# A change to a kernel

A Trainium2 kernel in raw Bass. Each change is traced through the code before it is run; then its result is given, and at the end why.

## The inputs

From the reference program:

~~~python
D_MODEL = 1024
BATCH = 1
SEQ = 256
DEPTH = 2
N_MIXERS = 2
N_A_LAYERS = (DEPTH + 1) // 2
N_B_LAYERS = DEPTH // 2
GLA_HEADS = 4
GLA_DK = (D_MODEL // 2) // GLA_HEADS
GLA_DV = D_MODEL // GLA_HEADS
GLA_GATE_RANK = 16
GLA_GATE_NORM = 16.0
GLA_CHUNK = 64
GLA_QK = GLA_HEADS * GLA_DK
GLA_V = GLA_HEADS * GLA_DV
GLA_IN = 2 * GLA_QK + 2 * GLA_V + 2 * GLA_GATE_RANK
DIFF_HEADS = 8
DIFF_DH = D_MODEL // DIFF_HEADS // 2
DIFF_QK = DIFF_HEADS * 2 * DIFF_DH
DIFF_V = DIFF_HEADS * 2 * DIFF_DH
DIFF_IN = 2 * DIFF_QK + DIFF_V
Q_BLOCK = 128
REL_BUCKETS = 32
REL_MAX_DIST = 128
D_FF = 2816
EPS = 1e-6
DEPTH_2 = 1
CTX_LEN = 256
GRID_W = 64
ATT_HEADS = 8
ATT_KV_HEADS = 2
ATT_GROUP = ATT_HEADS // ATT_KV_HEADS
ATT_HEAD_DIM = 64
WINDOW = 128
ATT_BLOCK = 128
ROPE_BASE = 10000.0
ROPE_AXIS_DIM = ATT_HEAD_DIM // 2
ML_HEADS = 4
ML_V_DIM = 128
ML_QK_DIM = 64
ML_CHUNK = 64
ML_CONV = 3
ATT_WIDTH = ATT_HEADS * ATT_HEAD_DIM
ATT_KV_WIDTH = ATT_KV_HEADS * ATT_HEAD_DIM
def setup_inputs(seed=0):
    out = dict(first_inputs(seed))
    for name, value in second_inputs(seed + 1).items():
        if name != "x":
            out[name + "_2"] = value
    return out
def setup_inputs(seed=0):
    import zlib
    import numpy as np
    out = dict(_drawn_inputs(seed))
    spreads = {}
    factors = {'gla_o_norm_g': 4.17,
     'diff_qk_norm_g': 4.176,
     'diff_subln_g': 6.499,
     'g_pre_mix_2': 5.955,
     'attn_sink_2': 8.0,
     'g_mlstm_out_2': 36.857,
     'g_post_mix_2': 18.347,
     'g_pre_ffn_2': 10.892,
     'g_post_ffn_2': 19.326}
    for name, (base, spread) in spreads.items():
        noise = np.random.default_rng([zlib.crc32(name.encode()), seed]).standard_normal(out[name].shape)
        drawn = base * np.exp(spread * noise) if base else spread * noise
        out[name] = __import__('jax').numpy.asarray(drawn.astype(out[name].dtype))
    for name, factor in factors.items():
        out[name] = (out[name] * factor).astype(out[name].dtype)
    return out
~~~

## The kernel

This version passes the check below. Parts that the changes do not touch are left out, as marked.

~~~python
from contextlib import ExitStack
import numpy as np
import concourse.bass as bass
from concourse import mybir
F32 = mybir.dt.float32
F32R = mybir.dt.float32r
U8 = mybir.dt.uint8
ALU = mybir.AluOpType
ACT = mybir.ActivationFunctionType
AX = mybir.AxisListType
P = 128
S = 256
D = 1024
KT = D // P
TT = S // P
FF = 2816
EPS = 1e-6
UC = 256
# ... lines 19 to 40 left out
def build_blocks(nc, A, C, out, stages=ALL_STAGES, scratch=None):
# ... lines 42 to 51 left out
    with ctx:
        def sb(name, shape, dt=F32):
            return ctx.enter_context(nc.sbuf_tensor(name, shape, dt))
        sems = {}
        def sem(name):
            if name not in sems:
                sems[name] = ctx.enter_context(nc.semaphore(name))
            return sems[name]
# ... lines 60 to 94 left out
        bank = [ctx.enter_context(nc.psum_tensor(f"bank{n}", [P, 512], F32)) for n in range(4)]
# ... lines 96 to 107 left out
        def split_hi(eng, u):
# ... lines 109 to 112 left out
            eng.activation(w_hi[:, slot, :], w_raw[:, slot, :], ACT.Copy).then_inc(sem("unit_hi"), 1)
        def split_lo(eng, u):
            slot = u % RING
            eng.wait_ge(sem("unit_hi"), u + 1)
            eng.tensor_tensor(w_lo[:, slot, :], w_raw[:, slot, :], w_hi[:, slot, :].bitcast(F32),
                              ALU.subtract).then_inc(sem("unit_split"), 1)
# ... lines 119 to 125 left out
        def split_next_lo(eng, name):
            if next_stage(name):
                split_lo(eng, base[next_stage(name)])
# ... lines 129 to 184 left out
        def norm_place(k):
            return bank[k // 2][:, (k % 2) * S:(k % 2 + 1) * S]
        def norm_vector(dve, n, h0, tok, g, mod=None, x=None, c0=0, unit=None):
            for t in range(TT):
                if t == 1 and unit is not None:
                    split_lo(dve, unit)
# ... lines 191 to 215 left out
        def norm_squares(eng, x, name=None, c0=0):
# ... lines 217 to 221 left out
        def norm_scalar(eng, n, h0, tok, g, mod=None):
            m = mods_before(n)
            for k in range(KT):
                if mod is None:
                    if k % 2 == 0:
                        eng.wait_ge(sem("norm_transposed"), 4 * n + k // 2 + 1)
                    eng.activation(h_hi[:, k, tok:tok + S], norm_place(k), ACT.Copy, scale=g(k))\
                        .then_inc(sem("h_hi_ready"), 1)
                else:
                    eng.wait_ge(sem("h_full_ready"), m * KT + k + 1)
                    eng.activation(h_hi[:, k, tok:tok + S], h_full[:, k, :], ACT.Copy)\
# ... lines 233 to 242 left out
        def keep_warm(pe, count):
            for _ in range(count):
                pe.matmul(bank[3][:, 0:P], ident[:, :], ident[:, :], start=True, stop=True)
# ... lines 246 to 256 left out
        GATE, UP, DOWN = bank[0], bank[1], acc
# ... lines 258 to 301 left out
        def ffn_scalar(eng, name):
            steps = index_ffn[name] * NI
            stage_norm_scalar(eng, name)
            for i in range(NI):
# ... lines 306 to 320 left out
                eng.activation(act_pair(name, i)[0], act_tiles, ACT.Copy).then_inc(sem("act_hi_ready"), 1)
# ... lines 322 to 330 left out
        def ffn_vector(eng, name):
            steps = index_ffn[name] * NI
            stage_norm_vector(eng, name)
            for i in range(NI):
                split_lo(eng, ffn_unit(name, i + 1, "gate") if i < NI - 1 else ffn_unit(name, i, "down"))
# ... lines 336 to 340 left out
                if i < NI - 1:
                    split_lo(eng, ffn_unit(name, i + 1, "up"))
# ... lines 343 to 345 left out
                if i < NI - 1:
                    split_lo(eng, ffn_unit(name, i, "down"))
                if ada_units(name, i):
                    ada_vector(eng, name, i)
                for j in range(ada_units(name, i + 1)):
                    split_lo(eng, ffn_unit(name, i + 1, "ada") + j)
# ... lines 352 to 439 left out
        def gla_scalar(eng, name):
            u = base[name]
            stage_norm_scalar(eng, name)
            def unit(n):
                if n + 3 < N_GLA_IN + 4:
                    split_hi(eng, u + n + 3)
                eng.wait_ge(sem("unit_used"), gla_unit_done(n))
                b = bank[n % 2]
                if n == 0:
                    eng.activation(gla_lr[0:32, :], b[96:128, 0:S], ACT.Copy).then_inc(sem("gla_copied"), 1)
                elif n < 5:
                    dst = (gla_q if n < 3 else gla_k)[:, 2 * ((n - 1) % 2):2 * ((n - 1) % 2) + 2, :]
                    eng.activation(dst.rearrange("p h t -> p (h t)"), b[:, :], ACT.Copy,
                                   scale=(GDK ** -0.5 if n < 3 else 1.0)).then_inc(sem("gla_copied"), 1)
                else:
                    dst = gla_g if n < 9 else gla_v
                    c = ((n - 5) % 4) * UC
                    eng.activation(dst[:, :, c:c + UC], b[:, :].rearrange("p (t c) -> p t c", t=TT),
                                   ACT.Silu if n < 9 else ACT.Copy).then_inc(sem("gla_copied"), 1)
            split_hi(eng, u + 2)
            unit(0)
            unit(1)
# ... lines 462 to 467 left out
            unit(2)
# ... lines 469 to 474 left out
            unit(3)
            unit(4)
# ... lines 477 to 484 left out
            for s in range(1, GLA_STEPS, 2):
                for n in range(s + 1, min(s + 3, GLA_STEPS)):
                    decay(n)
                unit(5 + s // 2)
# ... lines 489 to 495 left out
        def gla_vector(eng, name):
# ... lines 497 to 505 left out
            split_lo(eng, u + 2)
            split_lo(eng, u + 3)
# ... lines 508 to 514 left out
            split_lo(eng, u + 4)
            split_lo(eng, u + 5)
# ... lines 517 to 526 left out
            split_lo(eng, u + 6)
# ... lines 528 to 531 left out
            split_lo(eng, u + 7)
# ... lines 533 to 546 left out
            for t in range(TT):
                eng.tensor_copy(gla_s[:, t, t, :], bank[2 + t][:, :]).then_inc(sem("gla_kept"), 1)
            for s in range(GLA_STEPS):
# ... lines 550 to 563 left out
                if s % 2:
                    split_lo(eng, u + 8 + s // 2)
# ... lines 566 to 578 left out
            split_lo(eng, u + N_GLA_IN + 3)
# ... lines 580 to 626 left out
        def mixer_transpose(pe, name, src, ready):
            ready()
            for b in range(4):
                for k in range(2):
                    for t in range(TT):
                        kk = 2 * b + k
                        last = pe.transpose(bank[b][:, k * S + t * P:k * S + (t + 1) * P],
                                            src[:, t, kk * P:(kk + 1) * P], ident[:, :])
                last.then_inc(sem("mixer_transposed"), 1)
        def mixer_split_scalar(eng, name, scale_of=None):
            h0 = h_ready_before(name) + (16 if name == "mix" else 8)
            for b in range(4):
                eng.wait_ge(sem("mixer_transposed"), 4 * mixers_before(name) + b + 1)
                scale = scale_of(b) if scale_of else 1.0
                eng.activation(h_hi[:, 2 * b:2 * b + 2, S:2 * S], bank[b][:, :].rearrange("p (k t) -> p k t", k=2),
                               ACT.Copy, scale=scale).then_inc(sem("h_hi_ready"), 2)
        def mixer_split_vector(eng, name, scale_of=None):
            h0 = h_ready_before(name) + (16 if name == "mix" else 8)
            for b in range(4):
                eng.wait_ge(sem("h_hi_ready"), h0 + 2 * b + 2)
                scale = scale_of(b) if scale_of else 1.0
                eng.scalar_tensor_tensor(h_lo[:, 2 * b:2 * b + 2, S:2 * S],
                                         bank[b][:, :].rearrange("p (k t) -> p k t", k=2), scale,
# ... lines 650 to 657 left out
        def gla_tensor(pe, name):
# ... lines 659 to 661 left out
            def unit(n):
                if n >= 2:
                    pe.wait_ge(sem("gla_copied"), n - 1)
                b = bank[n % 2]
                if n == 0:
                    last = transposed_columns(pe, u, [b[:, 0:S]], S, S, h_wait=h0)
                elif n < 5:
                    last = transposed_columns(pe, u + n, [b[:, 0:S], b[:, S:2 * S]], S, S)
                else:
                    last = natural_columns(pe, u + n, [b[:, 0:UC], b[:, UC:2 * UC]], S)
                last.then_inc(sem("unit_used"), 1)
            unit(0)
            unit(1)
            pe.wait_ge(sem("gla_copied"), 1)
            pe.wait_ge(sem("small_loaded"), small_value())
            for z in range(8):
                d, h = z // 4, z % 4
                last = pe.matmul(acc_bank[z // 2][:, (z % 2) * S:(z % 2 + 1) * S],
                                 gla_w2[0:32, d, h * GDK:(h + 1) * GDK], gla_lr[0:32, :], start=True, stop=True)
                if z % 2:
                    last.then_inc(sem("gla_logits"), 1)
            for n in range(2, 5):
                unit(n)
            pe.wait_ge(sem("gla_copied"), 5)
            for t in range(TT):
                for h in range(GH):
                    c = slice(t * P, (t + 1) * P)
                    last = pe.matmul(bank[2 + t][:, h * P:(h + 1) * P], gla_k[:, h, c], gla_q[:, h, c],
                                     start=True, stop=True)
            last.then_inc(sem("gla_own"), 1)
            pe.wait_ge(sem("gla_min"), 8)
            for s in range(GLA_STEPS):
                m, backwards, _, _ = gla_level(s)
                pe.wait_ge(sem("gla_weighted"), s + 1)
                if s >= 2:
                    pe.wait_ge(sem("gla_kept"), 2 * s)
                w = gla_u[:, s % 2, :].rearrange("p (h t i) -> p h t i", h=GH, t=TT)
                if m < P:
                    pairs = [(0, 0), (1, 1)]
                else:
                    pairs = [(1, 0)] if backwards else [(0, 1)]
                for n, (j, i) in enumerate(pairs):
                    for h in range(GH):
                        last = pe.matmul(acc_bank[2 * (s % 2) + n][:, h * P:(h + 1) * P], w[:, h, j, :], w[:, h, i, :],
                                         start=True, stop=True)
                last.then_inc(sem("gla_scores"), 1)
                if s % 2:
                    unit(5 + s // 2)
            pe.wait_ge(sem("gla_copied"), N_GLA_IN)
            pe.wait_ge(sem("gla_kept"), 2 * GLA_STEPS + 2)
            for i in range(TT):
                for h in range(GH):
                    for j in range(TT):
                        last = pe.matmul(acc[:, i, h * GDV:(h + 1) * GDV], gla_s[:, j, i, h * P:(h + 1) * P],
                                         gla_v[:, j, h * GDV:(h + 1) * GDV], start=j == 0, stop=j == 1)
                last.then_inc(sem("gla_out"), 1)
            mixer_transpose(pe, name, gla_o, lambda: pe.wait_ge(sem("gla_normed"), 2 * GH))
            mixer_project(pe, name, u + N_GLA_IN)
        N_DIFF_IN = 12
        STRIP_COPIES = 16
        diff_e = region(0, 2, 2, 2 * S)
        diff_qkv = region(2048, N_DIFF_IN, TT, UC)
        diff_p = region(2048, 2, 2 * S)
        diff_pt = region(3072, 2, 2 * S)
        diff_o = region(4096, TT, D)
        diff_sq = region(8192, 8 * TT * UC)
        diff_q = region(8192, DH, S)
        diff_k = region(10240, DH, S)
        diff_osq = region(8192, TT * D)
        diff_bias = region(12288, DH, TT, S)
        diff_lv = region(16384, 4, DDH)
        diff_dot = region(16640, 2)
        diff_neg_lam = region(16642, 1)
        diff_qg = region(16643, 1)
        diff_og = region(16644, 1)
        diff_max = region(16648, DH, 4)
        diff_sum = region(16680, DH, 4)
        diff_inv = region(16712, DH, 4)
        diff_junk = region(16768, 2, DDH)
        bucket_in = region(12930, 2 * S)
        table_in = region(13442, DH)
        strip_out = region(17920, 2 * S)
        def diff_sync(sp, name):
            u = base[name]
            w = A["diff_w_in"][0].rearrange("(k p) c -> p k c", p=P)
            for j in range(N_DIFF_IN):
                load_unit(sp, u + j, w[:, :, j * UC:(j + 1) * UC])
            wo = A["diff_w_out"][0].rearrange("(n k p) c -> p n k c", p=P, k=2)
            for n in range(4):
                load_unit(sp, u + N_DIFF_IN + n, wo[:, n])
        def diff_scalar(eng, name):
            u = base[name]
            stage_norm_scalar(eng, name)
            split_hi(eng, u + 2)
# ... lines 756 to 771 stand in the diff
                eng.wait_ge(sem("diff_transposed"), hp + 1)
                eng.wait_ge(sem("diff_gains"), 2)
                eng.activation(diff_q[:, 2 * hp:2 * hp + 2, :].rearrange("p h t -> p (h t)"), acc_bank[hp], ACT.Copy,
                               scale=diff_qg[:, :]).then_inc(sem("diff_q_ready"), 1)
            def exps(h):
                eng.wait_ge(sem("diff_max_ready"), h + 1)
                for n in range(4):
                    c, t = n // 2, n % 2
                    e = diff_e[:, h % 2, c, t * S:(t + 1) * S]
                    eng.activation(e, e, ACT.Exp, bias=diff_max[:, h, n:n + 1], accum_out=diff_sum[:, h, n:n + 1])\
                        .then_inc(sem("diff_exps"), 1)
            exps(0)
            for h in range(DH):
                if h + 1 < DH:
                    exps(h + 1)
                eng.wait_ge(sem("diff_p_transposed"), h + 1)
# ... lines 788 to 793 stand in the diff
                    .then_inc(sem("diff_o_squared"), 1)
            mixer_split_scalar(eng, name, lambda b: diff_og[:, :])
            split_hi(eng, u + N_DIFF_IN + 3)
            split_next_hi(eng, name)
        def flat_qkv():
            return diff_qkv[:, :, :, :].rearrange("p a t c -> p (a t c)")
        def diff_vector(eng, name):
            u = base[name]
            stage_norm_vector(eng, name)
            split_lo(eng, u + 2)
            eng.wait_ge(sem("diff_loaded"), 16)
            for n in range(2):
                eng.scalar_tensor_tensor(diff_junk[:, n, :], diff_lv[:, 2 * n, :], 1.0, diff_lv[:, 2 * n + 1, :], ALU.mult,
                                         ALU.mult, accum_out=diff_dot[:, n:n + 1]).then_inc(sem("diff_dots"), 1)
            eng.tensor_scalar(diff_qg[:, :], cols[:, COL_QG:COL_QG + 1], DDH ** -0.5, None, ALU.mult)\
# ... lines 809 to 815 stand in the diff
                eng.wait_ge(sem("diff_squared"), t + 1)
                c = slice(t * 4 * TT * UC, (t + 1) * 4 * TT * UC)
# ... lines 818 to 829 stand in the diff
            for hp in range(4):
                eng.wait_ge(sem("diff_transposed"), 5 + hp)
                eng.tensor_scalar(diff_k[:, 2 * hp:2 * hp + 2, :].rearrange("p h t -> p (h t)"), bank[hp][:, :],
                                  cols[:, COL_KG:COL_KG + 1], None, ALU.mult).then_inc(sem("diff_k_ready"), 1)
            eng.wait_ge(sem("bias_loaded"), 16 * TT * P // STRIP_COPIES)
            def logits(h):
                eng.wait_ge(sem("diff_scores"), h + 1)
                for n in range(4):
                    c, t = n // 2, n % 2
                    eng.tensor_tensor_reduce(out=diff_e[:, h % 2, c, t * S:(t + 1) * S],
                                             in0=acc_bank[2 * (h % 2) + c][:, t * S:(t + 1) * S],
                                             in1=diff_bias[:, h, t, :], scale=1.0, scalar=-3.0e38, op0=ALU.add,
                                             op1=ALU.max, accum_out=diff_max[:, h, n:n + 1])\
                        .then_inc(sem("diff_maxed"), 1)
                eng.wait_ge(sem("diff_maxed"), 4 * h + 4)
                eng.tensor_scalar(diff_max[:, h, :], diff_max[:, h, :], -1.0, None, ALU.mult)\
                    .then_inc(sem("diff_max_ready"), 1)
            def combine(h):
                eng.wait_ge(sem("diff_exps"), 4 * h + 4)
                eng.reciprocal(diff_inv[:, h, :], diff_sum[:, h, :]).then_inc(sem("diff_inv_ready"), 1)
                eng.wait_ge(sem("diff_inv_ready"), h + 1)
                if h == 0:
                    eng.wait_ge(sem("diff_lam"), 1)
                eng.tensor_scalar(diff_inv[:, h, 2:4], diff_inv[:, h, 2:4], diff_neg_lam[:, :], None, ALU.mult)\
                    .then_inc(sem("diff_inv2_ready"), 1)
                eng.wait_ge(sem("diff_inv2_ready"), h + 1)
                for t in range(TT):
                    e2 = diff_e[:, h % 2, 1, t * S:(t + 1) * S]
                    eng.tensor_scalar(e2, e2, diff_inv[:, h, 2 + t:3 + t], None, ALU.mult)\
                        .then_inc(sem("diff_e2"), 1)
                if h >= 2:
                    eng.wait_ge(sem("diff_p_transposed"), h - 1)
                for t in range(TT):
                    eng.wait_ge(sem("diff_e2"), 2 * h + t + 1)
                    c = slice(t * S, (t + 1) * S)
                    eng.scalar_tensor_tensor(diff_p[:, h % 2, c], diff_e[:, h % 2, 0, c], diff_inv[:, h, t:t + 1],
                                             diff_e[:, h % 2, 1, c], ALU.mult, ALU.add)\
                        .then_inc(sem("diff_p_ready"), 1)
# ... lines 868 to 880 stand in the diff
            for t in range(TT):
                eng.wait_ge(sem("diff_o_squared"), t + 1)
                eng.tensor_reduce(ssq[:, t * DH:(t + 1) * DH],
                                  diff_osq[:, t * D:(t + 1) * D].rearrange("p (g d) -> p g d", d=P), AX.X, ALU.add)\
                    .then_inc(sem("diff_o_sums"), 1)
            eng.wait_ge(sem("mixer_rstd"), mixer_index(name, 2))
            for t in range(TT):
                g = diff_o[:, t, :].rearrange("p (g d) -> p g d", d=P)
                eng.tensor_tensor(g, g, rstd[:, t * DH:(t + 1) * DH].unsqueeze(2).broadcast_to([P, DH, P]), ALU.mult)\
                    .then_inc(sem("diff_normed"), 1)
            mixer_split_vector(eng, name, lambda b: diff_og[:, :])
            split_lo(eng, u + N_DIFF_IN + 3)
            split_next_lo(eng, name)
            residual_vector(eng, name, 1.0)
        def diff_pool(pool, name):
            stage_norm_pool(pool, name)
            k = index[name]
            for s in stages[:k]:
                if s == "gla":
                    pool.wait_ge(sem("x_updated"), 2 * index[s] + 2)
            if k == 0:
                store_strips(pool)
            pool.wait_ge(sem("strips_stored"), 16)
            pool.wait_ge(sem("cols_ready"), 1)
            for t in range(TT):
                for p in range(0, P, STRIP_COPIES):
                    src = bass.AP(scratch.tensor, S - 1 - t * P - p,
                                  [[2 * S - 1, STRIP_COPIES], [P * 2 * S, DH], [1, S]])
                    pool.dma_start(diff_bias[p:p + STRIP_COPIES, :, t, :], src).then_inc(sem("bias_loaded"), 16)
            pool.dma_start(diff_lv[:, :, :].rearrange("p a d -> p (a d)"),
                           A["diff_lambda"].rearrange("l a d -> l (a d)").broadcast_to([P, 4 * DDH]))\
                .then_inc(sem("diff_loaded"), 16)
            mixer_rstd(pool, name, 1, sem("diff_sums"), 2, 64, DDH)
            pool.wait_ge(sem("mixer_rstd"), mixer_index(name, 1))
            g = flat_qkv()[:, 4 * TT * UC:8 * TT * UC].rearrange("p (g d) -> p g d", d=DDH)
            pool.tensor_tensor(g, g, rstd[:, 32:64].unsqueeze(2).broadcast_to([P, 32, DDH]), ALU.mult)\
                .then_inc(sem("diff_scaled_k"), 1)
            mixer_rstd(pool, name, 2, sem("diff_o_sums"), 2, 2 * DH, P)
        def diff_tensor(pe, name):
            u = base[name]
# ... lines 921 to 930 stand in the diff
            pe.wait_ge(sem("h_ready"), h0 + KT)
            for n in range(8):
                if n == 0:
# ... lines 934 to 940 stand in the diff
                        c = hh * S + t * P
                        last = pe.transpose(b[:, c:c + P], diff_qkv[:, n, t, hh * P:(hh + 1) * P], ident[:, :])
                last.then_inc(sem("diff_transposed"), 1)
            def scores(h):
                if h == 0:
                    pe.wait_ge(sem("diff_q_ready"), 4)
                    pe.wait_ge(sem("diff_k_ready"), 4)
                if h >= 2:
                    pe.wait_ge(sem("diff_maxed"), 4 * (h - 2) + 4)
                for t in range(TT):
                    for c in range(2):
                        r = slice(c * DDH, (c + 1) * DDH)
                        last = pe.matmul(acc_bank[2 * (h % 2) + c][:, t * S:(t + 1) * S],
                                         diff_q[r, h, t * P:(t + 1) * P], diff_k[r, h, :], start=True, stop=True)
                last.then_inc(sem("diff_scores"), 1)
            scores(0)
            scores(1)
            for h in range(DH):
                pe.wait_ge(sem("diff_p_ready"), 2 * h + 2)
                if h >= 2:
                    pe.wait_ge(sem("diff_pt_ready"), h - 1)
                for k in range(TT):
                    for t in range(TT):
                        last = pe.transpose(bank[h % 2][:, k * S + t * P:k * S + (t + 1) * P],
                                            diff_p[:, h % 2, t * S + k * P:t * S + (k + 1) * P], ident[:, :])
# ... lines 966 to 977 stand in the diff
                last.then_inc(sem("diff_pv"), 1)
            mixer_transpose(pe, name, diff_o, lambda: pe.wait_ge(sem("diff_normed"), 2))
            mixer_project(pe, name, u + N_DIFF_IN)
        c_hi = h_hi[:, :, 0:P]
        c_lo = h_lo[:, :, 0:P]
        c_silu = ssq[:, 32:32 + 2 * KT]
        mod_rows = region(2048, 6 * D)
        ada_bias = region(8192 + P, 48)
        ada_bias_row = region(8192 + 2 * P, 2, D)
        post_gain_row = region(8192 + 2 * P + 2 * D, 2, D)
        halves = region(8192 + 2 * P + 4 * D, P + 2)
        ada_sum = region(8192 + 3 * P + 4 * D + 2, 4, KT, 2)
        ada_rows_in = region(8192 + 4 * P + 4 * D + 2, P)
        rows_in = region(8192, P)
        def ada_tensor(pe, u, i, j):
            if j == 0:
                if i == 1:
                    pe.wait_ge(sem("c_ready"), 1)
                else:
                    pe.wait_ge(sem("ada_copied"), i - 1)
            pe.wait_ge(sem("unit_split"), u + 1)
            hi, lo = as_columns(w_hi, u), as_columns(w_lo, u)
            o = bank[2][:, j * UC:(j + 1) * UC] if j < 2 else bank[3][:, 0:UC]
            for k in range(KT):
                pe.matmul(o, c_hi[:, k, :], hi[:, k, :], start=k == 0, stop=False)
                last = pe.matmul(o, c_lo[:, k, :], lo[:, k, :], start=False, stop=k == KT - 1)
            last.then_inc(sem("unit_used"), 1)
        def ada_vector(eng, name, i):
            eng.wait_ge(sem("unit_used"), ffn_unit(name, i, "ada") + ADA_PER_STEP)
            c = (i - 1) * ADA_PER_STEP * UC
            eng.tensor_copy(mod_rows[0:4, c:c + 2 * UC], bank[2][0:4, :])
            eng.tensor_copy(mod_rows[0:4, c + 2 * UC:c + 3 * UC], bank[3][0:4, 0:UC])\
                .then_inc(sem("ada_copied"), 1)
        ADA_SECTIONS = (0, 1, 3, 4)
        ADA_GATES = ((0, 2), (1, 5))
        def ada_finish_tensor(pe):
            pe.wait_ge(sem("ada_copied"), ADA_UNITS // ADA_PER_STEP)
            pe.wait_ge(sem("small_loaded"), small_value())
            for n, section in enumerate(ADA_SECTIONS):
                for k in range(KT):
                    c = section * D + k * P
                    at = (n * KT + k) * 2
                    last = pe.matmul(bank[2][:, at:at + 2], mod_rows[0:4, c:c + P], halves[0:4, 0:2],
                                     start=True, stop=True)
            last.then_inc(sem("ada_summed"), 1)
            for n in range(4):
                if n >= 1:
                    pe.wait_ge(sem("ada_taken"), n)
                c = ADA_GATES[n // 2][1] * D + (n % 2) * 512
                pe.matmul(bank[3 - n % 2][:, :], halves[0:4, 2:P + 2], mod_rows[0:4, c:c + 512], start=True,
                          stop=True).then_inc(sem("ada_summed"), 1)
        def ada_finish_vector(eng):
            eng.wait_ge(sem("ada_summed"), 1)
            eng.tensor_copy(ada_sum[:, :, :, :].rearrange("p a k c -> p (a k c)"), bank[2][:, 0:64])\
                .then_inc(sem("ada_taken"), 1)
            for n in range(4):
                eng.wait_ge(sem("ada_summed"), n + 2)
                c = slice((n % 2) * 512, (n % 2) * 512 + 512)
                eng.tensor_tensor(gate_row[:, n // 2, c], bank[3 - n % 2][:, :], ada_bias_row[:, n // 2, c], ALU.add)\
                    .then_inc(sem("ada_taken"), 1)
            eng.wait_ge(sem("ada_taken"), 1)
            for n, (who, shift, gain) in enumerate(((0, 0, COL_PREMIX), (1, 0, COL_PREMIX), (0, 2, COL_PREFFN))):
                section = ADA_SECTIONS[shift]
                eng.tensor_tensor(ada_col[:, n, 1, :], ada_sum[:, shift, :, who],
                                  ada_bias[:, section * KT:(section + 1) * KT], ALU.add)\
                    .then_inc(sem("ada_columns"), 1)
                eng.tensor_tensor(ada_col[:, n, 0, :], ada_sum[:, shift + 1, :, who],
                                  ada_bias[:, (section + 1) * KT:(section + 2) * KT], ALU.add)\
                    .then_inc(sem("ada_columns"), 1)
                eng.wait_ge(sem("ada_columns"), 3 * n + 2)
                eng.scalar_tensor_tensor(ada_col[:, n, 0, :], ada_col[:, n, 0, :], 1.0, cols[:, gain:gain + KT],
                                         ALU.add, ALU.mult).then_inc(sem("ada_columns"), 1)
        def ada_finish_pool(pool):
            pool.wait_ge(sem("ada_taken"), 5)
            pool.tensor_tensor(gate_row[:, :, :], gate_row[:, :, :], post_gain_row[:, :, :], ALU.mult)\
                .then_inc(sem("gates_ready"), 1)
        MIX_COL = [0, UC, 512, 2320 - P, 768, 1024, 1280, 1536, 1792, 2048]
        N_MIX_IN = len(MIX_COL)
        mix_out = region(0, TT, D)
        mix_ctx = region(4096, TT, D)
# ... lines 1058 to 1162 left out
        def mix_scalar(eng, name):
# ... lines 1164 to 1166 left out
            def unit(n):
                split_hi(eng, u + n + 3)
                eng.wait_ge(sem("unit_used"), u + n + 1)
                for j, number in enumerate(mix_banks(n)):
                    b = bank[MIX_BANK[number]]
                    two = b[:, :].rearrange("p (t c) -> p t c", t=2)
                    func = ACT.Copy
                    if n < 2:
                        dst = att_q[:, :, :].rearrange("p t (b g d) -> p t b g d", b=ATG, g=AKV)[:, :, :, n]
                        src = two.rearrange("p t (b d) -> p t b d", b=ATG)
                    elif n == 2:
                        dst, src = att_kv[:, 2 * j:2 * j + 2, :], two
                    elif n == 3:
                        dst, src = ml_gt[0:32, :], b[96:128, :]
                    elif n in (4, 5):
                        dst, src = ml_pad[:, 2 * (n - 4) + j, :, 1:S + 1], two
                    elif n in (6, 7):
                        dst, src = ml_v[:, 2 * j:2 * j + 2, (n - 6) * UC:(n - 5) * UC], two
                    else:
                        dst, src, func = ml_o[:, :, (n - 8) * UC:(n - 7) * UC], two, ACT.Sigmoid
                    eng.activation(dst, src, func).then_inc(sem("mix_copied"), 1)
            unit(0)
            unit(1)
            unit(2)
            unit(3)
            eng.wait_ge(sem("att_k_transposed"), 1)
            eng.activation(att_kt[:, :], acc_bank[0], ACT.Copy).then_inc(sem("att_k_ready"), 1)
# ... lines 1194 to 1203 left out
            for h in range(AH):
                if h + 1 < AH:
                    exps(h + 1)
                if h in (2, 4, 6):
                    unit(3 + h // 2)
# ... lines 1209 to 1211 left out
                eng.activation(att_pt[:, h % 2, 0, :], acc_bank[2], ACT.Copy).then_inc(sem("att_pt0_ready"), 1)
            eng.wait_ge(sem("ml_gates"), 1)
            b = [bank[MIX_BANK[number]] for number in mix_banks("gates")]
# ... lines 1215 to 1222 left out
            unit(7)
            unit(8)
            eng.wait_ge(sem("ml_fcol"), 1)
            eng.activation(st[:, 64:96], bank[MIX_BANK[mix_banks("fcol")[0]]][:, 0:32], ACT.Copy)\
# ... lines 1227 to 1230 left out
            unit(9)
# ... lines 1232 to 1240 left out
            for h in range(MH):
                eng.wait_ge(sem("ml_c_transposed"), h + 1)
                for t in range(TT):
                    eng.activation(ml_pt[:, t, :], bank[t][:, :], ACT.Copy).then_inc(sem("ml_pt_ready"), 1)
# ... lines 1245 to 1260 left out
        def mix_split_scalar(eng, name):
            for k in range(KT):
                if k % 2 == 0:
                    eng.wait_ge(sem("mixer_transposed"), 4 * mixers_before(name) + k // 2 + 1)
                eng.activation(h_hi[:, k, S:2 * S], bank[k // 2][:, (k % 2) * S:(k % 2 + 1) * S], ACT.Copy,
                               scale=mix_gain(k)).then_inc(sem("h_hi_ready"), 1)
        def mix_split_vector(eng, name):
            h0 = h_ready_before(name) + 16
            for k in range(KT):
                eng.wait_ge(sem("h_hi_ready"), h0 + 2 * (k // 2) + 2)
                eng.scalar_tensor_tensor(h_lo[:, k, S:2 * S], bank[k // 2][:, (k % 2) * S:(k % 2 + 1) * S],
# ... lines 1272 to 1295 left out
        def mix_vector(eng, name):
            u, n0, h0 = base[name], norms_before(name), h_ready_before(name)
            stage_norm_vector(eng, name)
            for n in range(2, 7):
                split_lo(eng, u + n)
# ... lines 1301 to 1317 left out
            def output(h):
# ... lines 1319 to 1323 left out
                for t in range(TT):
                    eng.tensor_scalar(mix_out[:, t, h * AHD:(h + 1) * AHD],
                                      bank[2 + h % 2][:, t * AHD:(t + 1) * AHD], att_inv[:, h * TT + t:h * TT + t + 1],
                                      None, ALU.mult).then_inc(sem("att_out"), 1)
            logits(0)
            for h in range(AH):
                if h + 1 < AH:
                    logits(h + 1)
                if h in (2, 4, 6):
                    split_lo(eng, u + 6 + h // 2)
# ... lines 1334 to 1354 left out
            split_lo(eng, u + 10)
# ... lines 1356 to 1370 left out
            split_lo(eng, u + 11)
            split_lo(eng, u + 12)
# ... lines 1373 to 1429 left out
            split_lo(eng, u + N_MIX_IN + 3)
            split_next_lo(eng, name)
            post_vector(eng, name, 0, 2)
        def ml_output(eng, h):
            eng.wait_ge(sem("ml_pv"), h + 1)
            eng.tensor_copy(mix_out[:, :, 512 + h * MDV:512 + (h + 1) * MDV],
                            bank[2 + h % 2][:, 0:TT * MDV].rearrange("p (t c) -> p t c", t=TT))\
                .then_inc(sem("ml_o_copied"), 1)
        def mix_tensor(pe, name):
# ... lines 1439 to 1444 left out
            def unit(n):
                numbers = mix_banks(n)
                for number in numbers:
                    free(number)
                b = [bank[MIX_BANK[number]] for number in numbers]
                views = [v[:, a * UC:(a + 1) * UC] for v in b for a in range(2)]
                if n < 2:
                    last = natural_columns(pe, u + n, views, S, h_wait=h0 + KT if n == 0 else None)
                elif n == 2:
                    last = natural_columns(pe, u + n, views, 0)
                elif n in (3, 4, 5):
                    last = transposed_columns(pe, u + n, [v[:, :] for v in b], 0, 2 * S)
                elif n in (6, 7):
                    last = natural_columns(pe, u + n, views, 0)
                else:
                    last = natural_columns(pe, u + n, views, S)
                last.then_inc(sem("unit_used"), 1)
            unit(0)
            unit(1)
            unit(2)
            unit(3)
# ... lines 1466 to 1489 left out
            for h in range(AH):
# ... lines 1491 to 1506 left out
                for t in range(TT):
                    for k in range(4):
                        last = pe.matmul(bank[2 + h % 2][:, t * AHD:(t + 1) * AHD], att_pt[:, h % 2, t, k * P:(k + 1) * P],
                                         att_kv[:, k, P + g * AHD:P + (g + 1) * AHD], start=k == 0, stop=k == 3)
                last.then_inc(sem("att_pv"), 1)
                if h % 2 and h < 6:
                    unit(4 + h // 2)
# ... lines 1514 to 1516 left out
            for kind in range(2):
                free(numbers[kind])
                last = pe.matmul(bank[MIX_BANK[numbers[kind]]][0:8, :], ml_gate_pick[0:32, kind, :], ml_gt[0:32, :],
                                 start=True, stop=True)
            last.then_inc(sem("ml_gates"), 1)
            unit(7)
            unit(8)
# ... lines 1524 to 1526 left out
            for d, rows in enumerate((ml_ff, ml_fb)):
                for t in range(TT):
                    at = (2 * d + t) * 8
                    last = pe.matmul(bank[MIX_BANK[number]][:, at:at + 8], rows[0:8, S + t * P:S + (t + 1) * P],
                                     ident[0:8, 0:8], start=True, stop=True)
            last.then_inc(sem("ml_fcol"), 1)
            unit(9)
# ... lines 1534 to 1553 left out
            for h in range(MH):
# ... lines 1555 to 1559 left out
                for t in range(TT):
                    for k in range(4):
                        last = pe.transpose(bank[t][:, k * P:(k + 1) * P], ml_w[h % 2][:, 0, t, k * P:(k + 1) * P],
# ... lines 1563 to 1569 left out
                for t in range(TT):
                    for k in range(4):
                        last = pe.matmul(bank[2 + h % 2][:, t * MDV:(t + 1) * MDV], ml_pt[:, t, k * P:(k + 1) * P],
# ... lines 1573 to 1629 left out
        def condition_scalar(eng):
            if with_ada:
# ... lines 1632 to 1635 left out
                eng.activation(c_hi[:, :, 0:2], both, ACT.Copy).then_inc(sem("c_hi_ready"), 1)
                eng.activation(c_lo[:, :, 0:2], both, ACT.Copy).then_inc(sem("c_hi_ready"), 1)
# ... lines 1638 to 1699 left out
        def stage_norm_vector(eng, name):
            norm_vector(eng, *stage_norm(name), x=x_sb, unit=base[name] + 1)
# ... lines 1702 to 1744 left out
        def _(eng):
            start_vector(eng)
            split_lo(eng, 0)
# ... lines 1748 to 1782 left out
    both = np.concatenate([np.zeros((S, S)), window], 1).astype(np.float32)
# ... lines 1784 to 1826 left out
~~~

## The check

Each version is built for the chip and then run in the instruction-level simulator with its race detector on. The run must end, and the outputs must be finite and agree with the reference within bounds. A version can fail by a data race, a semaphore race, a deadlock, NaN or inf, wrong values, a read of memory that it has not written, or a refusal by the build. The simulator fills memory that was never written with NaN and refuses most reads of bytes that still belong to an earlier tile. The race detector takes semaphore waits and drains, with what follows from them, as order. Queue order serves between TensorE's matmuls and transposes, except in the row-tile case below; on another engine it does not order a compute instruction's write after an earlier compute instruction's read, whatever the distance. It also counts as data races, when nothing orders them, two engines on one PSUM bank and 32-partition quadrant, reads included; two matmuls from different row tiles of one tiling mode into one bank and quadrant; and two Pool instructions in which different Q7 cores both read or both write the same 16 partitions, the cores being counted from each operand's start partition. A wait on an engine's compute instruction covers its earlier compute instructions. Most reads of SBUF or PSUM bytes last written under another tensor's name are refused, padding included.

## Change 1, to the kernel above

~~~diff
--- before.py
+++ after.py
@@ -756,16 +756,15 @@
             def unit(j):
                 split_hi(eng, u + j + 3)
                 eng.wait_ge(sem("unit_used"), u + j + 1)
-                eng.activation(diff_qkv[:, j, :, :].rearrange("p t c -> p (t c)"), bank[j % 3][:, :], ACT.Copy)\
+                b = bank[j % 3] if j < 8 else bank[3]
+                eng.activation(diff_qkv[:, j, :, :].rearrange("p t c -> p (t c)"), b[:, :], ACT.Copy)\
                     .then_inc(sem("diff_copied"), 1)
-            for j in range(9):
+            for j in range(8):
                 unit(j)
             for t in range(2):
                 eng.wait_ge(sem("diff_copied"), 4 * t + 4)
                 c = slice(t * 4 * TT * UC, (t + 1) * 4 * TT * UC)
                 eng.activation(diff_sq[:, c], flat_qkv()[:, c], ACT.Square).then_inc(sem("diff_squared"), 1)
-            for j in range(9, N_DIFF_IN):
-                unit(j)
             eng.wait_ge(sem("diff_dots"), 2)
             eng.activation(diff_dot[:, :], diff_dot[:, :], ACT.Exp).then_inc(sem("diff_exp_dots"), 1)
             for hp in range(4):
@@ -788,6 +787,8 @@
                 if h >= 2:
                     eng.wait_ge(sem("diff_pv"), h - 1)
                 eng.activation(diff_pt[:, h % 2, :], bank[h % 2][:, :], ACT.Copy).then_inc(sem("diff_pt_ready"), 1)
+                if h % 2 == 0:
+                    unit(8 + h // 2)
             eng.wait_ge(sem("diff_o_copied"), DH)
             for t in range(TT):
                 eng.activation(diff_osq[:, t * D:(t + 1) * D], diff_o[:, t, :], ACT.Square)\
@@ -809,7 +810,7 @@
                 .then_inc(sem("diff_gains"), 1)
             eng.tensor_scalar(diff_og[:, :], cols[:, COL_SUBLN:COL_SUBLN + 1], 1.0 - LAM_INIT, None, ALU.mult)\
                 .then_inc(sem("diff_gains"), 1)
-            for j in range(9):
+            for j in range(8):
                 split_lo(eng, u + j + 3)
             n_group = 4 * TT * UC // DDH
             for t in range(2):
@@ -818,12 +819,10 @@
                 eng.tensor_reduce(ssq[:, t * n_group:(t + 1) * n_group],
                                   diff_sq[:, c].rearrange("p (g d) -> p g d", d=DDH), AX.X, ALU.add)\
                     .then_inc(sem("diff_sums"), 1)
-                split_lo(eng, u + 12 + t)
             eng.wait_ge(sem("mixer_rstd"), mixer_index(name, 1))
             g = flat_qkv()[:, 0:4 * TT * UC].rearrange("p (g d) -> p g d", d=DDH)
             eng.tensor_tensor(g, g, rstd[:, 0:n_group].unsqueeze(2).broadcast_to([P, n_group, DDH]), ALU.mult)\
                 .then_inc(sem("diff_scaled_q"), 1)
-            split_lo(eng, u + 14)
             eng.wait_ge(sem("diff_exp_dots"), 1)
             eng.scalar_tensor_tensor(diff_neg_lam[:, :], diff_dot[:, 1:2], LAM_INIT, diff_dot[:, 0:1], ALU.subtract,
                                      ALU.subtract).then_inc(sem("diff_lam"), 1)
@@ -868,13 +867,15 @@
             def output(h):
                 eng.wait_ge(sem("diff_pv"), h + 1)
                 eng.tensor_copy(diff_o[:, :, h * P:(h + 1) * P],
-                                bank[2 + h % 2][:, 0:TT * P].rearrange("p (t c) -> p t c", t=TT))\
+                                bank[2][:, (h % 2) * S:(h % 2 + 1) * S].rearrange("p (t c) -> p t c", t=TT))\
                     .then_inc(sem("diff_o_copied"), 1)
             logits(0)
             for h in range(DH):
                 if h + 1 < DH:
                     logits(h + 1)
                 combine(h)
+                if h % 2 == 0:
+                    split_lo(eng, u + 11 + h // 2)
                 if h >= 1:
                     output(h - 1)
             output(DH - 1)
@@ -921,10 +922,10 @@
             stage_norm_tensor(pe, name)
             h0 = h_ready_before(name)
             def unit(j, h_wait=None):
-                b = bank[j % 3]
+                b = bank[j % 3] if j < 8 else bank[3]
                 natural_columns(pe, u + j, [b[:, 0:UC], b[:, UC:2 * UC]], S, h_wait)\
                     .then_inc(sem("unit_used"), 1)
-            for j in range(N_DIFF_IN):
+            for j in range(8):
                 if j >= 3:
                     pe.wait_ge(sem("diff_copied"), j - 2)
                 unit(j, None if j else h0)
@@ -934,7 +935,7 @@
                     pe.wait_ge(sem("diff_scaled_q"), 1)
                 if n == 4:
                     pe.wait_ge(sem("diff_scaled_k"), 1)
-                    pe.wait_ge(sem("diff_copied"), N_DIFF_IN)
+                    pe.wait_ge(sem("diff_copied"), 8)
                 b = acc_bank[n] if n < 4 else bank[n - 4]
                 for hh in range(2):
                     for t in range(TT):
@@ -966,12 +967,19 @@
                 last.then_inc(sem("diff_p_transposed"), 1)
                 if h + 2 < DH:
                     scores(h + 2)
+                if h % 2 == 0:
+                    if h >= 2:
+                        pe.wait_ge(sem("diff_copied"), 8 + h // 2)
+                    else:
+                        pe.wait_ge(sem("diff_k_ready"), 4)
+                    unit(8 + h // 2)
+                    pe.wait_ge(sem("diff_copied"), 9 + h // 2)
                 pe.wait_ge(sem("diff_pt_ready"), h + 1)
                 if h >= 2:
                     pe.wait_ge(sem("diff_o_copied"), h - 1)
                 for t in range(TT):
                     for k in range(TT):
-                        last = pe.matmul(bank[2 + h % 2][:, t * P:(t + 1) * P],
+                        last = pe.matmul(bank[2][:, (h % 2) * S + t * P:(h % 2) * S + (t + 1) * P],
                                          diff_pt[:, h % 2, k * S + t * P:k * S + (t + 1) * P],
                                          diff_qkv[:, 8 + h // 2, k, (h % 2) * P:(h % 2 + 1) * P],
                                          start=k == 0, stop=k == 1)
~~~

### Trace

1. The diff, hunk by hunk.
 - ACT `unit(j)`: source is `bank[j % 3]` for j < 8 and `bank[3]` for j = 8..11. The first loop covers units 0..7, and the loop over 9..11 after the squares goes.
 - ACT head loop: at even h, after the `diff_pt` copy, `unit(8 + h // 2)`.
 - DVE: the first split loop shrinks to `range(8)`. `split_lo(u + 12 + t)` and `split_lo(u + 14)` go.
 - DVE `output(h)`: reads `bank[2]`, column half h % 2, instead of `bank[2 + h % 2]`. At even h, `split_lo(eng, u + 11 + h // 2)` stands between `combine(h)` and `output(h - 1)`.
 - PE `unit`: same bank choice; loop over 8; the wait before the K transposes falls from 12 to 8.
 - PE head loop: even h projects unit 8 + h // 2 into `bank[3]`, with `diff_copied` and `diff_k_ready` waits; PV writes `bank[2]`, half h % 2.

2. Are the weight splits still complete and in order? ACT `split_hi` numbers: the early loop gives u+3..u+10, the head loop gives u+11, 12, 13, 14 at h = 0, 2, 4, 6, and the kept line gives u+15. DVE `split_lo`: early u+3..u+10, then u+11..u+14 at the same h, then u+15. Each unit is split once and in ascending order on both engines, so the counts for `unit_hi` and `unit_split` agree. PE unit 8 needs u+8 and unit 11 (h = 6) needs u+11, whose split is issued at DVE h = 0. The ring's waits inside `split_hi` stand in left-out lines, but the reuse distance of three units ahead is kept.

3. Do the early `diff_copied` values fit? Units 0..7 give 8 increments. Squares wait for 4 and 8. The PE wait for 8 before n = 4 covers ACT's last reads of banks 0..2 before K transposes write `bank[0]` to `bank[3]`. This matches.

4. Can the new head-loop waits form a cycle? At h = 0: DVE does logits(0), logits(1), combine(0). PE transposes P(0) and issues scores(2), which waits `diff_maxed` 4, already reached. It then waits `diff_k_ready` 4, projects unit 8, and waits `diff_copied` 9. ACT has done exps(1), waits `diff_p_transposed` 1, copies `diff_pt`, then runs `split_hi(u+11)`, waits `unit_used` u+9, and copies. PE issued unit 8 without needing anything after ACT's copy, so it proceeds. DVE's `split_lo(u+11)` waits `unit_hi` u+12, which ACT gives after `diff_p_transposed` 1, which follows combine(0). No loop.
 At h = 2: ACT waits `diff_pv` 1 before the copy; PV(0) precedes on PE. DVE blocks in `split_lo(u+12)` until ACT reaches it; that needs P(2) transposed, which needs combine(2), already issued. PV(2) waits `diff_o_copied` 1 from output(0) in DVE trip 1. At h = 6, unit 11 goes the same way with `diff_copied` 12. No cycle appears in the printed waits.

5. Who else uses `bank[3]` around unit 8? K transposes n = 7 write it and DVE reads it with hp = 3, giving `diff_k_ready` 4, which PE awaits. Later units wait `diff_copied` 8 + h // 2, meaning the previous copy out is complete. The final mixer transpose into `bank[3]` follows PE's wait for `diff_copied` 12.

6. SBUF aliasing: `diff_qkv` covers 2048..8191, with unit 8 starting at 2048 + 8*512 = 6144. `diff_p` is 2048..3071, `diff_pt` 3072..4095, and `diff_o` 4096..6143. Units 8..11 at 6144..8191 touch none of them, so late writes are clear. PV reads V unit 8 + h // 2 after PE's wait for 9 + h // 2 at even h; odd h reads the same unit. `h_hi` columns S..2S are replaced only after `mixer_transposed`, later than unit 11.

7. Now `bank[2]`. Does PV(h) ever run while DVE still reads the other half? PE before PV(h): `if h >= 2: pe.wait_ge(sem("diff_o_copied"), h - 1)`. That proves output(0)..output(h-2) have finished, not output(h-1). Under the former `bank[2 + h % 2]` the neighbouring heads used different banks, so that wait sufficed. Now both are in one bank, on all four quadrants.
 Trip h = 1: PV(1) writes `bank[2]` columns 256..511, with no `diff_o_copied` wait at all. DVE output(0) reads `bank[2]` columns 0..255 after `diff_pv` 1.

8. Could some other wait order output(0) before PV(1)? PV(1) needs `diff_pt_ready` 2. ACT gives that after exps(2), which needs `diff_max_ready` 3, from logits(2); DVE issues logits(2) in trip 1 before combine(1). ACT also needs `diff_p_transposed` 2, after `diff_p_ready` 4, from combine(1). DVE trip 1 is logits(2), combine(1), output(0), so everything PV(1) waits on stands before output(0) on the DVE queue. `scores(3)` waits `diff_maxed` 8, from logits(1), which is earlier still. The other direction is `diff_pv` 1, given by PV(0), so nothing makes output(0) wait for PV(1) either. The pair is unordered.

9. A middle trip: h = 4. PE waits `diff_o_copied` 3, so output(2) is done, plus `diff_copied` 11 from ACT's unit 10, whose chain goes through combine(4). output(3) comes after combine(4) and `split_lo(u+13)`, so it is again unordered against PV(4). At h = 7, PE waits 6, leaving output(6) open. The pattern recurs on every head from 1 on.

10. Do disjoint columns excuse it? The Trainium skill's PSUM page says a TensorE write with a VectorE read in the same bank and quadrant collides even at disjoint columns, and that PSUM should be guarded by bank and quadrant. The check counts the same pair as a data race. Accumulation bits are no extra worry: each head's two-step groups close before the next head starts on PE.

11. Weighing: splits, counters, aliasing and `bank[3]` hold up, and no deadlock is visible. The missing order between PV(h) and output(h-1) in `bank[2]` exists on every schedule from h = 1, before any output value could be compared. The forecast is a data race on a PSUM bank.

Verdict before the run: it fails with a data race (chance of passing: 4 in 100).

### Result

The version failed with a data race.

~~~text
PsumBankConflict: PSUM bank conflict (core 0): PE WRITE(bank2) and the earlier DVE READ(bank2) both use PSUM bank 6, partitions 0-31, and nothing orders them: the earlier instruction is DVE instruction #462 and engine PE is only synchronized with DVE instructions through #461.
Prior Instruction I-3057 : DVE TensorCopy wait:S[diff_pv]>=1 out=[dt.float32@arena_set+4096:[[18736, 128], [1024, 2], [1, 128]]] in=[dt.float32@bank2_set:[[512, 128], [1, 256]]]  update:S[diff_o_copied]++1
Current Instruction I-10509 :  PE Matmult wait:S[diff_pt_ready]>=2 out=[dt.float32@bank2_set+256:[[512, 128], [1, 128]]] in=[dt.float32@arena_set+6272:[[18736, 128], [1, 128]], dt.float32@arena_set+3584:[[18736, 128], [1, 128]]] start_tensor_calc=True stop_tensor_calc=False tile_size=(128, 128) tile_position=(0, 0) 
~~~

## Trying a fix

Steps 7 and 8 found this. The DVE read of `bank2`, columns 0 to 255, is output(0). The PE write at `bank2_set+256` is PV(1), released by `diff_pt_ready` 2. PE needs `diff_o_copied` h before PV(h) from h = 1, where it waits for h - 1 from h = 2.

~~~diff
--- before.py
+++ after.py
@@ -976,6 +976,6 @@
                     pe.wait_ge(sem("diff_copied"), 9 + h // 2)
                 pe.wait_ge(sem("diff_pt_ready"), h + 1)
-                if h >= 2:
-                    pe.wait_ge(sem("diff_o_copied"), h - 1)
+                if h >= 1:
+                    pe.wait_ge(sem("diff_o_copied"), h)
                 for t in range(TT):
                     for k in range(TT):
~~~

The wait makes output(h - 1) finish before PV(h) opens `bank[2]`, and `diff_pv` already orders the other direction. The new risk is a cycle. output(h - 1) needs PV(h - 1), scores(h + 1) and, at even h, the transposes of head h and `split_hi(u + 11 + h // 2)`; all printed PE work for these stands before the new wait. The left-out ring waits and a hidden fault in the moved projections remain, which weighs little. Chance of passing: 88 in 100.

The patched version passed the check.

The run confirms that waiting for the preceding head's `diff_o_copied` clears the fault, and that the moved projections and splits pass with it; the patched version was not run on a chip. The patch cures the fault by a real order. It gives up the overlap of PV(h) with output(h - 1), which one bank cannot allow. The fold into `bank[2]` and the units in the head loop stay. No other printed place needs mending.

## Why change 1 failed

The deciding rule is order by bank and quadrant, not by address, from the Trainium skill's PSUM page. Before the change, `bank[2 + h % 2]` kept neighbouring heads in different banks, so a wait reaching two heads back sufficed. The page reports `PSUM_COLLISION` and mostly wrong data for the reader. On a chip the result would be at risk whenever the two overlap in time; this kernel was not run on one.

The trace in hindsight. The forecast was right, by the true cause: steps 7 and 8 decided it, and both hold. Steps 2 and 4 rested partly on left-out ring waits in `split_hi`; the patched version keeps the same splits, moved units and `bank[3]` waits and passed, so those doubts settle in the simulator. The repeat at heads beyond 1 (step 9) was not shown by a run of its own, since the message stops at the first pair. No second fault appeared.

To carry over. When two alternating PSUM buffers are folded into column halves of one bank, recount the reuse wait: if another engine reads the buffers, it must cover that engine's read of the immediately preceding trip, because accesses of two engines to disjoint columns of one bank and quadrant still collide.
